# A change to a kernel

A Trainium2 kernel in Tile. Each change is traced through the code before it is run; then its result is given, and at the end why.

## The inputs

From the reference program:

~~~python
D_MODEL = 1024
BATCH = 1
SEQ = 2048
DEPTH = 1
EPS = 1e-6
ML_HEADS = 4
ML_QK = 64
ML_V = 128
ML_CONV = 4
ML_CHUNK = 64
MLA_HEADS = 8
MLA_NOPE = 64
MLA_ROPE = 32
MLA_V = 64
MLA_Q_RANK = 256
MLA_KV_RANK = 128
ROPE_THETA = 10000.0
Q_BLOCK = 128
D_FF = 4 * D_MODEL
ML_WIDTH = ML_HEADS * ML_V
MLA_WIDTH = MLA_HEADS * MLA_V
MIX_WIDTH = ML_WIDTH + MLA_WIDTH
QK_COLS = 2 * ML_HEADS * ML_QK
GATE_COLS = 2 * ML_HEADS
IN_WIDTH = QK_COLS + 2 * ML_WIDTH + GATE_COLS + MLA_Q_RANK + MLA_KV_RANK + MLA_ROPE
kernel_name = 'hybrid_mlstm_mla_sandwich'
_drawn_inputs = setup_inputs
def setup_inputs(seed: int = 0) -> dict:
    key = jax.random.key(seed)
    ks = jax.random.split(key, 20)
    def nrm(k, shape, scale):
        return jax.random.normal(k, shape, jnp.float32) * scale
    def gain(k, shape):
        return 1.0 + 0.05 * jax.random.normal(k, shape, jnp.float32)
    x = nrm(ks[0], (BATCH, SEQ, D_MODEL), 1.0)
    positions = jnp.broadcast_to(jnp.arange(SEQ, dtype=jnp.int32), (BATCH, SEQ))
    b_gates = jnp.concatenate([nrm(ks[3], (DEPTH, ML_HEADS), 0.1),
                               3.0 + nrm(ks[4], (DEPTH, ML_HEADS), 0.1)], axis=-1)
    return {
        'x': x,
        'positions': positions,
        'norm_pre_mix': gain(ks[1], (DEPTH, D_MODEL)),
        'w_in': nrm(ks[2], (DEPTH, D_MODEL, IN_WIDTH), D_MODEL ** -0.5),
        'b_gates': b_gates,
        'conv_w': nrm(ks[5], (DEPTH, ML_CONV, QK_COLS), ML_CONV ** -0.5),
        'conv_b': nrm(ks[6], (DEPTH, QK_COLS), 0.02),
        'ml_head_norm': gain(ks[7], (DEPTH, ML_WIDTH)),
        'q_norm': gain(ks[8], (DEPTH, MLA_Q_RANK)),
        'w_uq': nrm(ks[9], (DEPTH, MLA_Q_RANK, MLA_HEADS * (MLA_NOPE + MLA_ROPE)), MLA_Q_RANK ** -0.5),
        'kv_norm': gain(ks[10], (DEPTH, MLA_KV_RANK)),
        'w_ukv': nrm(ks[11], (DEPTH, MLA_KV_RANK, MLA_HEADS * (MLA_NOPE + MLA_V)), MLA_KV_RANK ** -0.5),
        'w_out': nrm(ks[12], (DEPTH, MIX_WIDTH, D_MODEL), MIX_WIDTH ** -0.5),
        'norm_post_mix': gain(ks[13], (DEPTH, D_MODEL)),
        'norm_pre_mlp': gain(ks[14], (DEPTH, D_MODEL)),
        'w_up': nrm(ks[15], (DEPTH, D_MODEL, D_FF), D_MODEL ** -0.5),
        'w_down': nrm(ks[16], (DEPTH, D_FF, D_MODEL), D_FF ** -0.5),
        'norm_post_mlp': gain(ks[17], (DEPTH, D_MODEL)),
    }
def setup_inputs(seed=0):
    import zlib
    import numpy as np
    out = dict(_drawn_inputs(seed))
    spreads = {}
    factors = {'conv_b': 22.158, 'q_norm': 8.0, 'kv_norm': 4.139, 'ml_head_norm': 8.0}
    for name, (base, spread) in spreads.items():
        noise = np.random.default_rng([zlib.crc32(name.encode()), seed]).standard_normal(out[name].shape)
        drawn = base * np.exp(spread * noise) if base else spread * noise
        out[name] = jnp.asarray(drawn.astype(out[name].dtype))
    for name, factor in factors.items():
        out[name] = (out[name] * factor).astype(out[name].dtype)
    return out
~~~

## The kernel

This version passes the check below. Parts that the changes do not touch are left out, as marked.

~~~python
import math
from contextlib import ExitStack
import numpy as np
import concourse.bass as bass
import concourse.tile as tile
from concourse import mybir
from concourse._compat import with_exitstack
F32 = mybir.dt.float32
F32R = mybir.dt.float32r
I32 = mybir.dt.int32
AF = mybir.ActivationFunctionType
ALU = mybir.AluOpType
AX = mybir.AxisListType
P = 128
SEQ = 2048
DM = 1024
KD = DM // P
TB = 512
NB = SEQ // TB
NT = SEQ // P
EPS = 1e-6
DFF = 4096
NH = 8
QSCALE2 = 96.0
NEG = -3.0e38
XDB = 3
C_CONVW, C_CONVB, C_GPRE, C_HN, C_QN, C_KVN, C_N = 0, 16, 20, 28, 32, 34, 35
K_ID, K_MASK, K_MASKT, K_INV, K_OFF, K_N = 0, 128, 640, 768, 769, 770
R_BG, R_POST, R_PRE, R_POSTM, R_N = 0, 8, 8 + DM, 8 + 2 * DM, 8 + 3 * DM
INV_FREQ_BITS = [
# ... lines 31 to 36 left out
ROUND_MAGIC = float(1.5 * 2**23)
def f32(ap):
    return ap.bitcast(F32)
@with_exitstack
def trunk(ctx: ExitStack, tc: tile.TileContext, x, xT, pos, wu, uqw, ukw, uvw, wout, wup, wdn, cols, rows, consts, out, dbg=None):
    nc = tc.nc
    PSUM = bass.MemoryType.PSUM
    DRAM = bass.MemoryType.DRAM
    vec, act, pool, pe = nc.vector, nc.scalar, nc.gpsimd, nc.tensor
    dma = nc.sync.dma_start
    def mm3(o, ah, al, bh, bl, start, stop):
        pe.matmul(o, ah, bh, start=start, stop=False)
        pe.matmul(o, ah, bl, start=False, stop=False)
        pe.matmul(o, al, bh, start=False, stop=stop)
    def sb(stack, name, bufs, side="left"):
        return stack.enter_context(tc.tile_pool(name=name, bufs=bufs, side=side, reuse_waits="tile"))
    def pp(stack, name, bufs, side="left"):
        return stack.enter_context(tc.tile_pool(name=name, bufs=bufs, side=side, space=PSUM, reuse_waits="tile"))
    top = ctx.enter_context(tc.tile_pool(name="top", bufs=1))
    dram = ctx.enter_context(tc.tile_pool(name="dram", bufs=1, space=DRAM))
    cst = top.tile([P, K_N], F32, tag="cst", name="cst")
    col = top.tile([P, C_N], F32, tag="col", name="col")
# ... lines 59 to 61 left out
    ones = top.tile([P, P], F32, tag="ones", name="ones")
    zeros = top.tile([16, P], F32, tag="zeros", name="zeros")
    mhalf = top.tile([P, 8], F32, tag="mhalf", name="mhalf")
    hT = dram.tile([DM, SEQ], F32, tag="hT", name="hT")
    krd = dram.tile([64, SEQ], F32, tag="krd", name="krd")
    trigd = dram.tile([64, SEQ], F32, tag="trigd", name="trigd")
    cd = dram.tile([3 * P, SEQ], F32, tag="cd", name="cd")
    sumd = dram.tile([NH, SEQ], F32, tag="sumd", name="sumd")
    recd = dram.tile([NH, SEQ], F32, tag="recd", name="recd")
    x1d = dram.tile([SEQ, DM], F32, tag="x1d", name="x1d")
    x1Td = dram.tile([DM, SEQ // 2], F32, tag="x1Td", name="x1Td")
    phr = ExitStack()
    b1 = sb(phr, "b1", 1, "right")
    b2 = sb(phr, "b2", 2, "right")
    ps1 = pp(phr, "ps1", 1, "right")
    ph = ExitStack()
    xp = sb(ph, "xp", 1)
    ld = sb(ph, "ld", 3)
    wp = sb(ph, "wp", 5)
    e2 = sb(ph, "e2", 2)
    psm = pp(ph, "psm", 2)
    dma(col, cols)
    def wload(b, u):
        wr = ld.tile([P, 1024], F32, tag="wr", name=f"wr{b}_{u}")
        dma(wr, wu[u])
        return wr
    def wsplit(b, u, wr):
        h = wp.tile([P, 1024], F32R, tag="wh", name=f"wh{b}_{u}")
        l = wp.tile([P, 1024], F32R, tag="wl", name=f"wl{b}_{u}")
        for e in range(2 if b == 0 and u == 0 else 1):
            s = slice(e * 512, e * 512 + 512) if b == 0 and u == 0 else slice(0, 1024)
            act.copy(h[:, s], wr[:, s])
            vec.tensor_tensor(l[:, s], wr[:, s], f32(h[:, s]), ALU.subtract)
        return h, l
    def xsplit(b):
        xh, xl = [], []
        for k in range(KD):
            xr = ld.tile([P, TB], F32, tag="xr", name=f"xr{b}_{k}")
            dma(xr, xT[k * P : (k + 1) * P, b * TB : (b + 1) * TB])
            bufs = 2 if k < XDB else 1
            h = xp.tile([P, TB], F32R, tag=f"xh{k}", name=f"xh{b}_{k}", bufs=bufs)
            l = xp.tile([P, TB], F32R, tag=f"xl{k}", name=f"xl{b}_{k}", bufs=bufs)
            g = col[:, C_GPRE + k : C_GPRE + k + 1]
            act.activation(h, xr, AF.Copy, scale=g)
            vec.scalar_tensor_tensor(l, xr, g, f32(h), ALU.mult, ALU.subtract)
            xh.append(h)
            xl.append(l)
        return xh, xl
    first = wload(0, 0)
    xs = xsplit(0)
    dma(cst, consts)
    vec.memset(ones, 1.0)
    vec.memset(zeros, 0.0)
    vec.memset(mhalf, -0.5)
    bg = b1.tile([P, 8], F32, tag="bg", name="bg")
    dma(bg, rows[:, R_BG : R_BG + 8].broadcast_to((P, 8)))
    halo = b1.tile([P, 4, 3], F32, tag="halo", name="halo")
    vec.memset(halo, 0.0)
    mrow = b1.tile([1, 20], F32, tag="mrow", name="mrow")
    vec.memset(mrow[:, 16:20], 0.0)
    cst8 = [b1.tile([P, 2, 129], F32, tag=f"C{p}", name=f"C{p}") for p in range(2)]
    for p in range(2):
        pool.memset(cst8[p], 0.0)
    vext = b1.tile([P, 4, 4, 129], F32, tag="vext", name="vext")
    pool.memset(vext[:, :, :, 128:129], 1.0)
    qbd = b1.tile([P, 2, 2, TB], F32, tag="qbd", name="qbd")
    pool.memset(qbd[0:64, :, 1], 0.0)
    pool.memset(qbd[64:128, :, 0], 0.0)
    def bcast_stat(ss, n, mul, add, nm):
        ms = e2.tile([P, n], F32, tag=f"ms{n}", name=f"ms{nm}")
        vec.tensor_scalar(ms, ss, mul, add, ALU.mult, ALU.add)
        rs = e2.tile([P, n], F32, tag=f"rs{n}", name=f"rs{nm}")
        pool.tensor_tensor(rs, ms, mhalf[:, :n], ALU.pow)
        pt = ps1.tile([P, 512], F32, tag="tr", name=f"pt{nm}")
        pe.transpose(pt[:n, :P], rs, ident)
        rr = e2.tile([n, P], F32, tag=f"rr{n}", name=f"rr{nm}")
        vec.tensor_copy(rr, pt[:n, :P])
        dd = dram.tile([1, n * P], F32, tag=f"dd{nm}", name=f"dd{nm}")
        dma(dd.rearrange("o (n p) -> (o n) p", p=P), rr)
        return rs, dd
    def xstats(b):
        ss = e2.tile([P, 4], F32, tag="ssx", name=f"ssx{b}")
        for t in range(4):
            xt = ld.tile([P, DM], F32, tag="wr", name=f"xt{b}_{t}")
            dma(xt, x[(b * 4 + t) * P : (b * 4 + t + 1) * P, :])
            act.activation(xt, xt, AF.Square, accum_out=ss[:, t : t + 1])
        rs, dd = bcast_stat(ss, 4, 1.0 / DM, EPS, f"x{b}")
        bc = e2.tile([P, TB], F32, tag="rsbc", name=f"rsbc{b}")
        dma(bc, dd.broadcast_to((P, TB)))
        return rs, bc
    def rope_tables():
        inv = cst[:, K_INV : K_INV + 1]
        off = cst[:, K_OFF : K_OFF + 1]
        off2 = b1.tile([P, 1], F32, tag="off2", name="off2")
        vec.tensor_scalar(off2, off, 2 * math.pi, None, ALU.mult)
        for q in range(2):
            pi = e2.tile([P, 512], I32, tag="raw", name=f"pi{q}")
            ang = e2.tile([P, 512], F32, tag="cy", name=f"ang{q}")
            kk = e2.tile([P, 512], F32, tag="cth", name=f"kk{q}")
# ... lines 161 to 177 left out
    for b in range(NB):
        rs_x, rs_bc = st_x[b]
        t0 = b * TB
        xh, xl = xs
        def mtile(u, wr=None):
            h, l = wsplit(b, u, wr if wr is not None else wload(b, u))
            ps = psm.tile([P, TB], F32, tag="mm", name=f"mm{b}_{u}")
            for k in range(KD):
                s = slice(k * P, (k + 1) * P)
                mm3(ps, h[:, s], l[:, s], xh[k], xl[k], k == 0, k == KD - 1)
            return ps
        ps = mtile(0, first if b == 0 else None)
        G = e2.tile([P, TB], F32, tag="G", name=f"G{b}", bufs=1)
        vec.tensor_tensor(G, ps, rs_bc, ALU.mult)
        dma(krd[:, t0 : t0 + TB], G[64:128, :])
        gp = ps1.tile([P, 512], F32, tag="tr", name=f"gp{b}")
        for c in range(4):
            pe.transpose(gp[:, c * 8 : c * 8 + 8], G[0:8, c * P : (c + 1) * P], ident[0:8, 0:8])
        gt = b2.tile([P, 4, 8], F32, tag="gt", name=f"gt{b}")
        vec.tensor_tensor(gt, gp[:, 0:32].rearrange("p (c e) -> p c e", e=8), bg.rearrange("p (o e) -> p o e", o=1).broadcast_to((P, 4, 8)), ALU.add)
        st = b2.tile([P, 2, 4, 4], F32, tag="st", name=f"st{b}")
        vec.tensor_copy(st[:, 0], gt[:, :, 0:4])
        fg = gt[:, :, 4:8]
        sm = b2.tile([P, 6, 4, 4], F32, tag="sm", name=f"sm{b}")
        a_, T_, z_, z2, p_, mf = (sm[:, i] for i in range(6))
        vec.scalar_tensor_tensor(a_, fg, -1.0, fg, ALU.mult, ALU.max)
        act.activation(T_, a_, AF.Tanh, scale=0.5)
        vec.tensor_scalar(z_, T_, 3.0, None, ALU.add)
# ... lines 206 to 214 left out
        rp_ = ps1.tile([P, 512], F32, tag="tr", name=f"rp{b}")
        for i in range(2):
            pe.transpose(rp_[0:16, i * P : (i + 1) * P], st[:, i].rearrange("p c h -> p (c h)"), ident)
        R = b2.tile([16, 9, P], F32, tag="R", name=f"R{b}", bufs=1)
# ... lines 219 to 224 left out
        bea = b2.tile([16, 2], F32, tag="bea", name=f"bea{b}")
        vec.tensor_copy(bea[:, 0:1], rb[:, 127:128])
        vec.tensor_tensor(bea[:, 1:2], rb[:, 127:128], rcm[:, 127:128], ALU.add)
        tp = ps1.tile([P, 512], F32, tag="tr", name=f"tp{b}")
        for i in range(2):
            pe.transpose(tp[0:1, i * 16 : i * 16 + 16], bea[:, i : i + 1], ident[0:16, 0:16])
        rw1 = b2.tile([1, 5, 4, 4], F32, tag="rw1", name=f"rw1{b}")
# ... lines 232 to 241 left out
        tp2 = ps1.tile([P, 512], F32, tag="tr", name=f"tp2{b}")
# ... lines 243 to 245 left out
        mc = b2.tile([16, 2], F32, tag="mc", name=f"mc{b}")
        vec.tensor_copy(mc, tp2[0:16, 0:2])
        sp = b2.tile([P, 4, 2], F32, tag="sp", name=f"sp{b}")
# ... lines 249 to 255 left out
        act.activation(rem, rm, AF.Exp, scale=-1.0)
        act.activation(rkw, ru, AF.Exp, bias=mc[:, 1:2])
        wd = dram.tile([2, 16, P], F32, tag=f"wd{b}", name=f"wd{b}")
        dma(wd[0], rw)
        dma(wd[1], riw)
        tp3 = ps1.tile([P, 512], F32, tag="tr", name=f"tp3{b}")
        for i, r in enumerate((ru, rem, rkw)):
            pe.transpose(tp3[:, i * 16 : i * 16 + 16], r, ident[0:16, 0:16])
        tm = b2.tile([P, 3, 4, 4], F32, tag="tm", name=f"tm{b}")
        vec.tensor_copy(tm, tp3[:, 0:48].rearrange("p (a c h) -> p a c h", a=3, c=4))
        kT = b2.tile([P, 2, TB], F32, tag="kT", name=f"kT{b}", bufs=1)
        for t in range(4):
            ps = mtile(1 + t)
            raw = e2.tile([P, TB + 3], F32, tag="raw", name=f"raw{b}_{t}")
# ... lines 270 to 272 left out
            y = e2.tile([P, TB], F32, tag="cy", name=f"cy{b}_{t}")
            th = e2.tile([P, TB], F32, tag="cth", name=f"cth{b}_{t}")
# ... lines 275 to 286 left out
        for c in range(4):
            ps = psm.tile([P, TB], F32, tag="mm", name=f"mv{b}_{c}")
            s = slice(c * P, (c + 1) * P)
            for k in range(KD):
                h, l = vu[k // 2]
                m = slice((k % 2) * 512, (k % 2) * 512 + 512)
                mm3(ps, xh[k][:, s], xl[k][:, s], h[:, m], l[:, m], k == 0, k == KD - 1)
            act.activation(vext[:, c, :, 0:128], ps.rearrange("p (h e) -> p h e", h=4), AF.Copy, scale=rs_x[:, c : c + 1])
        if b + 1 < NB:
            st_x[b + 1] = xstats(b + 1)
        gate = b2.tile([P, 4, TB], F32, tag="gate", name=f"gate{b}", bufs=1)
        for h in range(4):
            ps = mtile(9 + h)
            vec.tensor_tensor(gate[:, h], ps, rs_bc, ALU.mult)
            act.activation(gate[:, h], gate[:, h], AF.Tanh, scale=0.5)
            vec.tensor_scalar(gate[:, h], gate[:, h], 1.0, col[:, C_HN + h : C_HN + h + 1], ALU.add, ALU.mult)
        ssp = ps1.tile([P, 512], F32, tag="tr", name=f"ssp{b}")
        cc = e2.tile([P, 3, TB], F32, tag="cc", name=f"cc{b}", bufs=1)
        for i in range(3):
            ps = mtile(13 + i)
            vec.tensor_tensor(cc[:, i], ps, rs_bc, ALU.mult)
            sq = e2.tile([P, TB], F32, tag="cth", name=f"sq{b}_{i}")
            act.activation(sq, cc[:, i], AF.Square)
            for c in range(4):
                pe.matmul(ssp[:, i * 4 + c : i * 4 + c + 1], sq[:, c * P : (c + 1) * P], ones[:, 0:1], start=True, stop=True)
        ssc = e2.tile([P, 12], F32, tag="ssc", name=f"ssc{b}")
        vec.tensor_copy(ssc, ssp[:, 0:12])
        ss8 = e2.tile([P, 8], F32, tag="ss8", name=f"ss8{b}")
        vec.tensor_tensor(ss8[:, 0:4], ssc[:, 0:4], ssc[:, 4:8], ALU.add)
        vec.tensor_scalar(ss8[:, 0:4], ss8[:, 0:4], QSCALE2 / 256, QSCALE2 * EPS, ALU.mult, ALU.add)
        vec.tensor_scalar(ss8[:, 4:8], ssc[:, 8:12], 1.0 / 128, EPS, ALU.mult, ALU.add)
        _, dd = bcast_stat(ss8, 8, 1.0, 0.0, f"c{b}")
        cbc = e2.tile([P, 2, TB], F32, tag="cbc", name=f"cbc{b}", bufs=1)
        dma(cbc.rearrange("p a t -> p (a t)"), dd.broadcast_to((P, 2 * TB)))
        for i in range(3):
            pool.tensor_tensor(cc[:, i], cc[:, i], cbc[:, i // 2], ALU.mult)
        dma(cd[:, t0 : t0 + TB].rearrange("(i p) t -> p i t", p=P), cc)
        if b + 1 < NB:
            xs = xsplit(b + 1)
        if b == 0:
            rope_tables()
        if b == NB - 1:
            ph.close()
        for c in range(4):
            cs = slice(c * P, (c + 1) * P)
            sps = ps1.tile([P, 4, P], F32, tag="S", name=f"S{b}_{c}", bufs=2)
            for p in range(2):
                pe.matmul(sps[:, 2 * p : 2 * p + 2], kT[:, p, cs], qbd[:, p, :, cs], start=True, stop=True)
            E = b2.tile([P, 4, P], F32, tag="E", name=f"E{b}_{c}")
            dma(
# ... lines 337 to 339 left out
            iwbc = b2.tile([P, 2, P], F32, tag="iwbc", name=f"iwbc{b}_{c}")
# ... lines 341 to 349 left out
            qs = b2.tile([P, 2, P], F32, tag="qs", name=f"qs{b}_{c}")
# ... lines 351 to 353 left out
            num = ps1.tile([P, 2, 512], F32, tag="num", name=f"num{b}_{c}")
# ... lines 355 to 358 left out
            kt = ps1.tile([P, 2, P], F32, tag="kv", name=f"kt{b}_{c}")
            for p in range(2):
                pe.transpose(kt[:, p], kT[:, p, cs], ident)
            kw = b2.tile([P, 2, 2, 64], F32, tag="kw", name=f"kw{b}_{c}")
# ... lines 363 to 366 left out
            for p in range(2):
                kv = ps1.tile([P, 2, 129], F32, tag="kv", name=f"kv{b}_{c}_{p}")
                pe.matmul(kv, kw[:, p], vext[:, c, 2 * p : 2 * p + 2], start=True, stop=True)
                for hh in range(2):
                    s = slice(hh * 64, hh * 64 + 64)
                    vec.scalar_tensor_tensor(cst8[p][s, hh], cst8[p][s, hh], sp[s, c, p : p + 1], kv[s, hh], ALU.mult, ALU.add)
            numv = num[:, :, 0:258].rearrange("p q (e d) -> p q e d", e=2)
            sm2 = b2.tile([P, 5, 2, 2], F32, tag="sm2", name=f"sm2{b}_{c}")
            dp, d2, ssn, t2, rr = (sm2[:, i] for i in range(5))
            vec.tensor_tensor(dp, numv[:, :, :, 128], tm[:, 1, c].rearrange("p (q e) -> p q e", q=2), ALU.max)
            vec.scalar_tensor_tensor(dp, numv[:, :, :, 128], -1.0, dp, ALU.mult, ALU.max)
            jk = b2.tile([P, P], F32, tag="jk", name=f"jk{b}_{c}")
            for h in range(4):
                act.activation(jk, numv[:, h // 2, h % 2, 0:128], AF.Square, accum_out=ssn[:, h // 2, h % 2 : h % 2 + 1])
            vec.tensor_tensor(d2, dp, dp, ALU.mult)
            vec.tensor_scalar(d2, d2, 4 * EPS, None, ALU.mult)
            vec.scalar_tensor_tensor(t2, ssn, 4.0 / 128, d2, ALU.mult, ALU.add)
            pool.tensor_tensor(rr.rearrange("p q e -> p (q e)"), t2.rearrange("p q e -> p (q e)"), mhalf[:, 0:4], ALU.pow)
            hn = b2.tile([P, 2, 2, P], F32, tag="hn", name=f"hn{b}_{c}")
            for q in range(2):
                vec.tensor_tensor(hn[:, q], numv[:, q, :, 0:128], rr[:, q].rearrange("p (e o) -> p e o", o=1).broadcast_to((P, 2, P)), ALU.mult)
            ht = ps1.tile([P, 4, P], F32, tag="S", name=f"ht{b}_{c}", bufs=2)
            for h in range(4):
                pe.transpose(ht[:, h], hn[:, h // 2, h % 2], ident)
            ho = b2.tile([P, 4, P], F32, tag="ho", name=f"ho{b}_{c}")
            vec.tensor_tensor(ho, ht, gate[:, :, cs], ALU.mult)
            dma(hT[0:512, t0 + c * P : t0 + (c + 1) * P].rearrange("(h p) t -> p h t", p=P), ho)
    pa = ExitStack()
    pc = ExitStack()
    av = sb(pa, "av", 1)
    pq = pp(pa, "pq", 1)
    pm = pp(pa, "pm", 1)
    a1 = sb(pc, "a1", 1)
    a2 = sb(pc, "a2", 2)
    trig = a1.tile([P, SEQ], F32, tag="trig", name="trig")
    pool.memset(trig[0:64, :], 1.0)
    dma(trig[64:128, :], trigd)
    def split(nm, src, shape, pl, tag):
        raw = a2.tile(shape, F32, tag="tq", name=f"{nm}r")
        dma(raw, src)
        h = pl.tile(shape, F32R, tag=f"{tag}h", name=f"{nm}h")
        l = pl.tile(shape, F32R, tag=f"{tag}l", name=f"{nm}l")
        act.copy(h, raw)
        vec.tensor_tensor(l, raw, f32(h), ALU.subtract)
        return h, l
    Qh, Ql, Kh, Kl = [], [], [], []
    krt = []
    def qkset(s, pl):
        for lst, n, v in ((Qh, "Qh", None), (Ql, "Ql", 0.0), (Kh, "Kh", 1.0), (Kl, "Kl", 0.0)):
            t = pl.tile([97, SEQ], F32R, tag=f"{n}{s}", name=f"{n}{s}")
            if v is not None:
                pool.memset(f32(t[96:97, :]), v)
            lst.append(t)
    ch, cl = {}, {}
    ukh, ukl = split("uk", ukw, [P, 512], a1, "uk")
    qkset(0, av)
    for b in range(NB):
        bs = slice(b * TB, (b + 1) * TB)
        for i in (2, 0, 1):
            raw = a2.tile([P, TB], F32, tag="tr", name=f"craw{b}_{i}")
            dma(raw, cd[i * P : (i + 1) * P, b * TB : (b + 1) * TB])
            h = a1.tile([P, TB], F32R, tag=f"ch{i}_{b}", name=f"ch{i}_{b}")
            l = a1.tile([P, TB], F32R, tag=f"cl{i}_{b}", name=f"cl{i}_{b}")
            g = col[:, C_QN + i : C_QN + i + 1]
            act.activation(h, raw, AF.Copy, scale=g)
            vec.scalar_tensor_tensor(l, raw, g, f32(h), ALU.mult, ALU.subtract)
            ch[i, b], cl[i, b] = h, l
        G = a2.tile([P, TB], F32, tag="tq", name=f"kG{b}")
        dma(G[64:128, :], krd[:, bs])
        t1 = a2.tile([P, TB], F32, tag="tr", name=f"kt1{b}")
        vec.tensor_tensor(t1[64:96], G[64:96], trig[64:96, bs], ALU.mult)
        vec.tensor_tensor(G[64:96], G[96:128], trig[96:128, bs], ALU.mult)
        pool.tensor_tensor(t1[64:96], t1[64:96], G[64:96], ALU.add)
        act.copy(Kh[0][64:96, bs], t1[64:96])
        vec.tensor_tensor(Kl[0][64:96, bs], t1[64:96], f32(Kh[0][64:96, bs]), ALU.subtract)
    uvh, uvl = split("uv", uvw, [P, 512], a1, "uv")
    Vh = av.tile([P, NT, 4, 66], F32R, tag="Vh", name="Vh")
    Vl = av.tile([P, NT, 4, 66], F32R, tag="Vl", name="Vl")
    pool.memset(f32(Vh[:, :, :, 64:66]), 1.0)
    pool.memset(f32(Vl[:, :, :, 64:66]), 0.0)
    def vpair(g, t):
        m = slice(g * 256, g * 256 + 256)
        ps = pq.tile([P, 2, 256], F32, tag="q", name=f"v{g}_{t}")
        for d in range(2):
            b, o = (t + d) // 4, ((t + d) % 4) * P
            mm3(ps[:, d], ch[2, b][:, o : o + P], cl[2, b][:, o : o + P], uvh[:, m], uvl[:, m], True, True)
        pv = ps.rearrange("p d (h e) -> p d h e", h=4)
        act.copy(Vh[:, t : t + 2, :, 0:64], pv)
        vec.tensor_tensor(Vl[:, t : t + 2, :, 0:64], pv, f32(Vh[:, t : t + 2, :, 0:64]), ALU.subtract)
    uq = {}
    def prep_q(h, b):
        s = h % 2
        if b == 0:
            uq[h] = split(f"uq{h}", uqw[h], [P, 256], a2, "uq")
        uh, ul = uq[h]
        bs = slice(b * TB, (b + 1) * TB)
        ps = pq.tile([P, TB], F32, tag="q", name=f"qq{h}_{b}")
        for k in range(2):
            mm3(ps, uh[:, k * P : (k + 1) * P], ul[:, k * P : (k + 1) * P], ch[k, b], cl[k, b], k == 0, k == 1)
        tq = a2.tile([P, TB], F32, tag="tq", name=f"tq{h}_{b}")
        tr = a2.tile([P, TB], F32, tag="tr", name=f"tr{h}_{b}")
        vec.tensor_tensor(tq[0:96], ps[0:96], trig[0:96, bs], ALU.mult)
        vec.tensor_tensor(tr[64:96], ps[96:128], trig[96:128, bs], ALU.mult)
        pool.tensor_tensor(tq[64:96], tq[64:96], tr[64:96], ALU.add)
        act.copy(Qh[s][0:96, bs], tq[0:96])
        vec.tensor_tensor(Ql[s][0:96, bs], tq[0:96], f32(Qh[s][0:96, bs]), ALU.subtract)
    def prep_k(h, b):
        s = h % 2
        bs = slice(b * TB, (b + 1) * TB)
        ps = pq.tile([P, TB], F32, tag="q", name=f"kk{h}_{b}")
        m = slice(h * 64, h * 64 + 64)
        mm3(ps[0:64], ukh[:, m], ukl[:, m], ch[2, b], cl[2, b], True, True)
        act.copy(Kh[s][0:64, bs], ps[0:64])
        vec.tensor_tensor(Kl[s][0:64, bs], ps[0:64], f32(Kh[s][0:64, bs]), ALU.subtract)
    mps = {}
    mpools = [pm]
    def max_piece(h, qb, j, kb):
        s = h % 2
        if (j, kb) == (0, 0):
            mps[h, qb] = a2.tile([P, 4, 4], F32, tag="mp", name=f"mp{h}_{qb}")
        mp = mps[h, qb]
        q0 = qb * TB + j * P
        n = TB if kb < qb else (j + 1) * P
        ps = mpools[(j + kb) % len(mpools)].tile([P, TB], F32, tag="m", name=f"m{h}_{qb}_{j}_{kb}")
        pe.matmul(ps[:, :n], Qh[s][0:96, q0 : q0 + P], Kh[s][0:96, kb * TB : kb * TB + n], start=True, stop=True)
        if kb < qb:
            vec.tensor_reduce(mp[:, j, kb : kb + 1], ps, axis=AX.X, op=ALU.max)
        else:
            jk = a2.tile([P, TB], F32, tag="jk", name=f"jk{h}_{qb}_{j}", bufs=1)
            vec.tensor_tensor_reduce(
                out=jk[:, :n], in0=ps[:, :n], in1=maskneg[:, 512 - n :], op0=ALU.add, op1=ALU.max, scale=1.0, scalar=NEG,
                accum_out=mp[:, j, kb : kb + 1],
            )
    def max_end(h, qb):
        s = h % 2
        mx = a2.tile([P, 4], F32, tag="mx", name=f"mx{h}_{qb}")
        vec.tensor_reduce(mx, mps[h, qb][:, :, 0 : qb + 1], axis=AX.X, op=ALU.max)
        pt = pq.tile([P, TB], F32, tag="q", name=f"mt{h}_{qb}")
        pe.transpose(pt[0:4, 0:P], mx, ident)
        mr = a2.tile([4, P], F32, tag="mr", name=f"mr{h}_{qb}")
        vec.tensor_copy(mr, pt[0:4, 0:P])
        mw = a2.tile([97, TB], F32, tag="mw", name=f"mw{h}_{qb}", bufs=1)
        for j in range(4):
            dma(mw[96:97, j * P : (j + 1) * P], mr[j : j + 1, :])
        act.activation(Qh[s][96:97, qb * TB : (qb + 1) * TB], mw[96:97], AF.Copy, scale=-1.0)
    def fillers(h):
        f = []
        for b in range(NB):
            f.append(lambda b=b: prep_k(h, b))
            f.append(lambda b=b: prep_q(h, b))
        for qb in range(NB):
            for j in range(4):
                for kb in range(qb + 1):
                    f.append(lambda qb=qb, j=j, kb=kb: max_piece(h, qb, j, kb))
            f.append(lambda qb=qb: max_end(h, qb))
        return f
    f0 = fillers(0)
    for f in f0[:8]:
        f()
    for t in range(0, NT, 2):
        vpair(0, t)
    for f in f0[8:]:
        f()
    phr.close()
    pr = ExitStack()
    ar = sb(pr, "ar", 1, "right")
    ar2 = sb(pr, "ar2", 2, "right")
    pm2 = pp(pr, "pm2", 1, "right")
    pS = pp(pr, "pS", 3, "right")
    po = pp(pr, "po", 2, "right")
    mpools.append(pm2)
    qkset(1, ar)
    for b in range(NB):
        bs = slice(b * TB, (b + 1) * TB)
        act.copy(Kh[1][64:96, bs], f32(Kh[0][64:96, bs]))
        act.copy(Kl[1][64:96, bs], f32(Kl[0][64:96, bs]))
    def attend(h, qb, fill):
        s, hv = h % 2, h % 4
        o = po.tile([P, TB], F32, tag="o", name=f"o{h}_{qb}")
        last = 4 * qb + 3
        late = []
        def step(kt):
            j = max(0, kt - 4 * qb)
            n = TB - j * P
            q0, k0 = qb * TB + j * P, kt * P
            S = pS.tile([P, TB], F32, tag="S", name=f"S{h}_{qb}_{kt}")
            qs, ks = slice(q0, q0 + n), slice(k0, k0 + P)
            mm3(S[:, :n], Kh[s][:, ks], Kl[s][:, ks], Qh[s][:, qs], Ql[s][:, qs], True, True)
            if kt >= 4 * qb:
                vec.tensor_tensor(S[:, 0:P], S[:, 0:P], maskT, ALU.add)
            p = ar2.tile([P, TB], F32, tag="p", name=f"p{h}_{qb}_{kt}")
            hi = ar2.tile([P, TB], F32R, tag="ph", name=f"ph{h}_{qb}_{kt}", bufs=4)
            lo = ar2.tile([P, TB], F32R, tag="pl", name=f"pl{h}_{qb}_{kt}", bufs=4)
            act.activation(hi[:, :n], S[:, :n], AF.Exp)
            act.activation(p[:, :n], S[:, :n], AF.Exp)
            (pool if kt % 4 == 3 else vec).tensor_tensor(lo[:, :n], p[:, :n], f32(hi[:, :n]), ALU.subtract)
            def pv():
                oo = o[0:66, j * P :]
                pe.matmul(oo, Vh[:, kt, hv, :], hi[:, :n], start=(kt == 0), stop=False)
                pe.matmul(oo, Vl[:, kt, hv, :], hi[:, :n], start=False, stop=False)
                pe.matmul(oo, Vh[:, kt, hv, :], lo[:, :n], start=False, stop=(kt == last))
            return pv
        def end():
            ot = ar2.tile([65, TB], F32, tag="ot", name=f"ot{h}_{qb}")
            act.copy(ot, o[0:65])
            bs = slice(qb * TB, (qb + 1) * TB)
            dma(hT[512 + h * 64 : 576 + h * 64, bs], ot[0:64])
            dma(sumd[h : h + 1, bs], ot[64:65])
        for kt in range(last + 1):
            yield step(kt), (end if kt == last else None)
    LAG = 2
    late = []
    def drain(n):
        while len(late) > n:
            pv, end = late.pop(0)
            pv()
            if end is not None:
                end()
    for h in range(NH):
        fill = fillers(h + 1) if h + 1 < NH else []
        if h == 4:
            fill = [lambda t=t: vpair(1, t) for t in range(4, NT, 2)] + fill
        total, done, n = len(fill), 0, 0
        for qb in range(NB):
            for item in attend(h, qb, fill):
                late.append(item)
                n += 1
                want = min(total, -(-total * n // 38))
                while done < want:
                    fill[done]()
                    done += 1
                drain(LAG)
        if h == 3:
            drain(0)
            for t in range(0, 4, 2):
                vpair(1, t)
        if h == NH - 1:
            drain(0)
        if h >= 1 or h == NH - 1:
            for g in ([h - 1] if h < NH - 1 else [h - 1, h]):
                sm = ar2.tile([P, 16], F32, tag="rsm", name=f"rsm{g}")
                dma(sm, sumd[g].rearrange("(p e) -> p e", e=16))
                vec.reciprocal(sm, sm)
                dma(recd[g].rearrange("(p e) -> p e", e=16), sm)
# ... lines 611 to 613 left out
    if dbg == "p2":
        for i in range(4):
            nc.sync.dma_start(out[i * 512 : (i + 1) * 512].rearrange("r d -> (r d)"), hT[i * 256 : (i + 1) * 256].rearrange("r d -> (r d)"))
        nc.sync.dma_start(out[0:16].rearrange("r d -> (r d)"), recd.rearrange("r d -> (r d)"))
        return
    HB = SEQ // 2
    FC = 2
    NF = DFF // P
    mlp = sb(ctx, "mlp", 1)
    x1h = [[mlp.tile([P, TB], F32R, tag=f"x1h{k}_{s}", name=f"x1h{k}_{s}") for s in range(2)] for k in range(KD)]
    x1l = [[mlp.tile([P, TB], F32R, tag=f"x1l{k}_{s}", name=f"x1l{k}_{s}") for s in range(2)] for k in range(KD)]
    ss2 = mlp.tile([P, NT], F32, tag="ss2", name="ss2")
    gcol = mlp.tile([P, KD], F32, tag="gcol", name="gcol")
    nc.sync.dma_start(gcol, rows[:, R_PRE : R_PRE + DM].rearrange("o (k p) -> p (o k)", p=P))
    with ExitStack() as ph:
# ... lines 629 to 632 left out
        gpost = o1.tile([P, DM], F32, tag="gpost", name="gpost")
        nc.sync.dma_start(gpost, rows[:, R_POST : R_POST + DM].broadcast_to((P, DM)))
        woh, wol = [], []
        def load_wo(k):
            raw = o2.tile([P, DM], F32, tag="wor", name=f"wor{k}")
            nc.sync.dma_start(raw, wout[k * P : (k + 1) * P, :])
            h = o1.tile([P, DM], F32R, tag=f"woh{k}", name=f"woh{k}")
            l = o1.tile([P, DM], F32R, tag=f"wol{k}", name=f"wol{k}")
            act.copy(h, raw)
            vec.tensor_tensor(l, raw, f32(h), ALU.subtract)
            woh.append(h)
            wol.append(l)
        GT = 2
        for blk in range(NB):
            x1s = []
            for gi in range(4 // GT):
# ... lines 649 to 651 left out
                pss = [pmm.tile([P, 2, 512], F32, tag="mm", name=f"op{t0}_{t}") for t in range(GT)]
                for k in range(KD):
                    if blk == 0 and gi == 0:
                        load_wo(k)
                    raw = o2.tile([P, n], F32, tag="hr", name=f"hr{t0}_{k}")
                    nc.sync.dma_start(raw, hT[k * P : (k + 1) * P, t0 : t0 + n])
                    if k >= 4:
                        rb = o2.tile([P, n], F32, tag="rb", name=f"rb{t0}_{k}")
# ... lines 660 to 663 left out
                    h = o1.tile([P, n], F32R, tag=f"hh{k}", name=f"hh{t0}_{k}")
                    l = o1.tile([P, n], F32R, tag=f"hl{k}", name=f"hl{t0}_{k}")
# ... lines 666 to 672 left out
                for t in range(GT):
                    ti = t0 // P + t
                    ps = pss[t].rearrange("p c d -> p (c d)")
                    sm = o2.tile([P, 4], F32, tag="osm", name=f"osm{ti}")
                    y1 = o2.tile([P, DM], F32, tag="y1", name=f"y1{ti}", bufs=1)
# ... lines 678 to 680 left out
                    xt = o2.tile([P, DM], F32, tag="xt", name=f"xt{ti}")
                    nc.sync.dma_start(xt, x[ti * P : (ti + 1) * P, :])
                    x1 = o1.tile([P, DM], F32, tag=f"x1{ti % 5}", name=f"x1{ti}")
# ... lines 684 to 688 left out
            for k in range(KD):
                pt = ptr.tile([P, 4, P], F32, tag="t", name=f"xtr{blk}_{k}")
# ... lines 691 to 697 left out
                else:
                    xg = o2.tile([P, TB], F32, tag="xg", name=f"xg{blk}_{k}")
# ... lines 700 to 705 left out
    with ExitStack() as ph:
# ... lines 707 to 711 left out
        gpm = m1.tile([P, DM], F32, tag="gpm", name="gpm")
        nc.sync.dma_start(gpm, rows[:, R_POSTM : R_POSTM + DM].broadcast_to((P, DM)))
        v2 = m1.tile([P, NT], F32, tag="v2", name="v2")
        vec.tensor_scalar(v2, ss2, 1.0 / DM, EPS, ALU.mult, ALU.add)
        vec.reciprocal(v2, v2)
        y = m1.tile([P, HB // P, DM], F32, tag="y", name="y")
        def weight(nm, src, tag, bufs):
            raw = m2.tile([P, DM], F32, tag="wr", name=f"{nm}r")
            nc.sync.dma_start(raw, src)
            h = m2.tile([P, DM], F32R, tag=f"{tag}h", name=f"{nm}h", bufs=bufs)
            l = m2.tile([P, DM], F32R, tag=f"{tag}l", name=f"{nm}l", bufs=bufs)
            act.copy(h, raw)
            vec.tensor_tensor(l, raw, f32(h), ALU.subtract)
            return h, l
        def up(hb, f):
            uh, ul = weight(f"u{hb}_{f}", wup[f], "u", 2)
            hh = m3.tile([P, HB], F32R, tag="hh", name=f"hh{hb}_{f}")
            hl = m3.tile([P, HB], F32R, tag="hl", name=f"hl{hb}_{f}")
            for s in range(2):
                ps = pu.tile([P, TB], F32, tag="u", name=f"pu{hb}_{f}_{s}")
# ... lines 732 to 734 left out
                r = m2.tile([P, TB], F32, tag="r", name=f"r{hb}_{f}_{s}")
# ... lines 736 to 741 left out
        def finish(hb, t):
            ti = hb * 8 + t
            sm = m2.tile([P, 4], F32, tag="fsm", name=f"fsm{ti}")
            jk = m2.tile([P, DM], F32, tag="wr", name=f"fj{ti}")
# ... lines 746 to 751 left out
            xt = m2.tile([P, DM], F32, tag="wr", name=f"fx{ti}")
# ... lines 753 to 756 left out
        for hb in range(2):
            if hb == 1:
                for k in range(KD):
                    for s in range(2):
                        raw = m2.tile([P, TB], F32, tag="r", name=f"xr{k}_{s}")
                        nc.sync.dma_start(raw, x1Td[k * P : (k + 1) * P, s * TB : (s + 1) * TB])
                        h = mlp.tile([P, TB], F32R, tag=f"x1h{k}_{s}", name=f"x1h{k}_{s}b")
                        l = mlp.tile([P, TB], F32R, tag=f"x1l{k}_{s}", name=f"x1l{k}_{s}b")
# ... lines 765 to 768 left out
            for c in range(NF // FC):
# ... lines 770 to 776 left out
                for t in range(HB // P):
                    ts = slice(t * P, (t + 1) * P)
                    for e in range(2):
                        m = slice(e * 512, e * 512 + 512)
                        ps = pd.tile([P, 512], F32, tag="d", name=f"pd{hb}_{c}_{t}_{e}")
# ... lines 782 to 793 left out
    def unit(c):
        return c.reshape(KD, P, P).transpose(1, 0, 2).reshape(P, KD * P)
# ... lines 796 to 810 left out
    uvw = np.ascontiguousarray(ukv[:, :, 64:].reshape(P, 512))
    wup = np.ascontiguousarray(a["w_up"][0].reshape(KD, P, DFF // P, P).transpose(2, 1, 0, 3).reshape(DFF // P, P, DM))
    def cv(v):
        return v.reshape(-1, P).T
# ... lines 815 to 842 left out
def build(arrays, dbg=None):
    import concourse.bacc as bacc
    nc = bacc.Bacc("TRN2", target_bir_lowering=False, num_devices=1)
    args = [
        nc.dram_tensor(f"in_{n}_dram", v.shape, mybir.dt.from_np(v.dtype), kind="ExternalInput").ap() for n, v in arrays.items()
    ]
    out = nc.dram_tensor("out_0_dram", (SEQ, DM), F32, kind="ExternalOutput").ap()
    with tile.TileContext(nc) as tc:
        trunk(tc, *args, out, dbg=dbg)
    return nc
def kernel(**inputs):
    from concourse.bass_utils import run_bass_kernel_spmd
    arrays = prepare(inputs)
    nc = build(arrays)
    r = run_bass_kernel_spmd(nc, [{f"in_{n}_dram": v for n, v in arrays.items()}], core_ids=[0])
    return r.results[0]["out_0_dram"].reshape(1, SEQ, DM)
~~~

## The check

Each version is built for the chip and then run in the instruction-level simulator with its race detector on. The run must end, and the outputs must be finite and agree with the reference within bounds. A version can fail by a data race, a semaphore race, a deadlock, NaN or inf, wrong values, a read of memory that it has not written, or a refusal by the build. The simulator fills memory that was never written with NaN and refuses most reads of bytes that still belong to an earlier tile. Tile gives a tile its slot at its first write; tiles of one tag take their slots in the order in which the code first writes them, while other ready work may be reordered; a deadlock over slots is found when the kernel is built. The race detector takes semaphore waits and drains, with what follows from them, as order. Queue order serves between TensorE's matmuls and transposes, except in the row-tile case below; on another engine it does not order a compute instruction's write after an earlier compute instruction's read, whatever the distance. It also counts as data races, when nothing orders them, two engines on one PSUM bank and 32-partition quadrant, reads included; two matmuls from different row tiles of one tiling mode into one bank and quadrant; and two Pool instructions in which different Q7 cores both read or both write the same 16 partitions, the cores being counted from each operand's start partition. A wait on an engine's compute instruction covers its earlier compute instructions. Most reads of SBUF or PSUM bytes last written under another tensor's name are refused, padding included.

## Change 1, to the kernel above

~~~diff
--- before.py
+++ after.py
@@ -63,9 +63,9 @@
     zeros = top.tile([16, P], F32, tag="zeros", name="zeros")
     mhalf = top.tile([P, 8], F32, tag="mhalf", name="mhalf")
     hT = dram.tile([DM, SEQ], F32, tag="hT", name="hT")
-    krd = dram.tile([64, SEQ], F32, tag="krd", name="krd")
+    krds = [dram.tile([64, TB], F32, tag=f"krd{b}", name=f"krd{b}") for b in range(NB)]
     trigd = dram.tile([64, SEQ], F32, tag="trigd", name="trigd")
-    cd = dram.tile([3 * P, SEQ], F32, tag="cd", name="cd")
+    cds = [dram.tile([3 * P, TB], F32, tag=f"cd{b}", name=f"cd{b}") for b in range(NB)]
     sumd = dram.tile([NH, SEQ], F32, tag="sumd", name="sumd")
     recd = dram.tile([NH, SEQ], F32, tag="recd", name="recd")
     x1d = dram.tile([SEQ, DM], F32, tag="x1d", name="x1d")
@@ -88,8 +88,8 @@
     def wsplit(b, u, wr):
         h = wp.tile([P, 1024], F32R, tag="wh", name=f"wh{b}_{u}")
         l = wp.tile([P, 1024], F32R, tag="wl", name=f"wl{b}_{u}")
-        for e in range(2 if b == 0 and u == 0 else 1):
-            s = slice(e * 512, e * 512 + 512) if b == 0 and u == 0 else slice(0, 1024)
+        for e in range(2 if b == 0 and u == 13 else 1):
+            s = slice(e * 512, e * 512 + 512) if b == 0 and u == 13 else slice(0, 1024)
             act.copy(h[:, s], wr[:, s])
             vec.tensor_tensor(l[:, s], wr[:, s], f32(h[:, s]), ALU.subtract)
         return h, l
@@ -107,7 +107,7 @@
             xh.append(h)
             xl.append(l)
         return xh, xl
-    first = wload(0, 0)
+    first = wload(0, 13)
     xs = xsplit(0)
     dma(cst, consts)
     vec.memset(ones, 1.0)
@@ -186,10 +186,31 @@
                 s = slice(k * P, (k + 1) * P)
                 mm3(ps, h[:, s], l[:, s], xh[k], xl[k], k == 0, k == KD - 1)
             return ps
-        ps = mtile(0, first if b == 0 else None)
+        ssp = ps1.tile([P, 512], F32, tag="tr", name=f"ssp{b}")
+        cc = e2.tile([P, 3, TB], F32, tag="cc", name=f"cc{b}", bufs=1)
+        for i in range(3):
+            ps = mtile(13 + i, first if b == 0 and i == 0 else None)
+            vec.tensor_tensor(cc[:, i], ps, rs_bc, ALU.mult)
+            sq = e2.tile([P, TB], F32, tag="cth", name=f"sq{b}_{i}")
+            act.activation(sq, cc[:, i], AF.Square)
+            for c in range(4):
+                pe.matmul(ssp[:, i * 4 + c : i * 4 + c + 1], sq[:, c * P : (c + 1) * P], ones[:, 0:1], start=True, stop=True)
+        ssc = e2.tile([P, 12], F32, tag="ssc", name=f"ssc{b}")
+        vec.tensor_copy(ssc, ssp[:, 0:12])
+        ss8 = e2.tile([P, 8], F32, tag="ss8", name=f"ss8{b}")
+        vec.tensor_tensor(ss8[:, 0:4], ssc[:, 0:4], ssc[:, 4:8], ALU.add)
+        vec.tensor_scalar(ss8[:, 0:4], ss8[:, 0:4], QSCALE2 / 256, QSCALE2 * EPS, ALU.mult, ALU.add)
+        vec.tensor_scalar(ss8[:, 4:8], ssc[:, 8:12], 1.0 / 128, EPS, ALU.mult, ALU.add)
+        _, dd = bcast_stat(ss8, 8, 1.0, 0.0, f"c{b}")
+        cbc = e2.tile([P, 2, TB], F32, tag="cbc", name=f"cbc{b}", bufs=1)
+        dma(cbc.rearrange("p a t -> p (a t)"), dd.broadcast_to((P, 2 * TB)))
+        for i in range(3):
+            vec.scalar_tensor_tensor(cc[:, i], cc[:, i], col[:, C_QN + i : C_QN + i + 1], cbc[:, i // 2], ALU.mult, ALU.mult)
+        dma(cds[b].rearrange("(i p) t -> p i t", p=P), cc)
+        ps = mtile(0)
         G = e2.tile([P, TB], F32, tag="G", name=f"G{b}", bufs=1)
         vec.tensor_tensor(G, ps, rs_bc, ALU.mult)
-        dma(krd[:, t0 : t0 + TB], G[64:128, :])
+        dma(krds[b], G[64:128, :])
         gp = ps1.tile([P, 512], F32, tag="tr", name=f"gp{b}")
         for c in range(4):
             pe.transpose(gp[:, c * 8 : c * 8 + 8], G[0:8, c * P : (c + 1) * P], ident[0:8, 0:8])
@@ -300,27 +321,6 @@
             vec.tensor_tensor(gate[:, h], ps, rs_bc, ALU.mult)
             act.activation(gate[:, h], gate[:, h], AF.Tanh, scale=0.5)
             vec.tensor_scalar(gate[:, h], gate[:, h], 1.0, col[:, C_HN + h : C_HN + h + 1], ALU.add, ALU.mult)
-        ssp = ps1.tile([P, 512], F32, tag="tr", name=f"ssp{b}")
-        cc = e2.tile([P, 3, TB], F32, tag="cc", name=f"cc{b}", bufs=1)
-        for i in range(3):
-            ps = mtile(13 + i)
-            vec.tensor_tensor(cc[:, i], ps, rs_bc, ALU.mult)
-            sq = e2.tile([P, TB], F32, tag="cth", name=f"sq{b}_{i}")
-            act.activation(sq, cc[:, i], AF.Square)
-            for c in range(4):
-                pe.matmul(ssp[:, i * 4 + c : i * 4 + c + 1], sq[:, c * P : (c + 1) * P], ones[:, 0:1], start=True, stop=True)
-        ssc = e2.tile([P, 12], F32, tag="ssc", name=f"ssc{b}")
-        vec.tensor_copy(ssc, ssp[:, 0:12])
-        ss8 = e2.tile([P, 8], F32, tag="ss8", name=f"ss8{b}")
-        vec.tensor_tensor(ss8[:, 0:4], ssc[:, 0:4], ssc[:, 4:8], ALU.add)
-        vec.tensor_scalar(ss8[:, 0:4], ss8[:, 0:4], QSCALE2 / 256, QSCALE2 * EPS, ALU.mult, ALU.add)
-        vec.tensor_scalar(ss8[:, 4:8], ssc[:, 8:12], 1.0 / 128, EPS, ALU.mult, ALU.add)
-        _, dd = bcast_stat(ss8, 8, 1.0, 0.0, f"c{b}")
-        cbc = e2.tile([P, 2, TB], F32, tag="cbc", name=f"cbc{b}", bufs=1)
-        dma(cbc.rearrange("p a t -> p (a t)"), dd.broadcast_to((P, 2 * TB)))
-        for i in range(3):
-            pool.tensor_tensor(cc[:, i], cc[:, i], cbc[:, i // 2], ALU.mult)
-        dma(cd[:, t0 : t0 + TB].rearrange("(i p) t -> p i t", p=P), cc)
         if b + 1 < NB:
             xs = xsplit(b + 1)
         if b == 0:
@@ -375,7 +375,7 @@
             dp, d2, ssn, t2, rr = (sm2[:, i] for i in range(5))
             vec.tensor_tensor(dp, numv[:, :, :, 128], tm[:, 1, c].rearrange("p (q e) -> p q e", q=2), ALU.max)
             vec.scalar_tensor_tensor(dp, numv[:, :, :, 128], -1.0, dp, ALU.mult, ALU.max)
-            jk = b2.tile([P, P], F32, tag="jk", name=f"jk{b}_{c}")
+            jk = b2.tile([P, P], F32, tag="jk", name=f"jk{b}_{c}", bufs=1)
             for h in range(4):
                 act.activation(jk, numv[:, h // 2, h % 2, 0:128], AF.Square, accum_out=ssn[:, h // 2, h % 2 : h % 2 + 1])
             vec.tensor_tensor(d2, dp, dp, ALU.mult)
@@ -388,7 +388,7 @@
             ht = ps1.tile([P, 4, P], F32, tag="S", name=f"ht{b}_{c}", bufs=2)
             for h in range(4):
                 pe.transpose(ht[:, h], hn[:, h // 2, h % 2], ident)
-            ho = b2.tile([P, 4, P], F32, tag="ho", name=f"ho{b}_{c}")
+            ho = b2.tile([P, 4, P], F32, tag="ho", name=f"ho{b}_{c}", bufs=1)
             vec.tensor_tensor(ho, ht, gate[:, :, cs], ALU.mult)
             dma(hT[0:512, t0 + c * P : t0 + (c + 1) * P].rearrange("(h p) t -> p h t", p=P), ho)
     pa = ExitStack()
@@ -419,27 +419,32 @@
             lst.append(t)
     ch, cl = {}, {}
     ukh, ukl = split("uk", ukw, [P, 512], a1, "uk")
+    uvh, uvl = split("uv", uvw, [P, 512], a1, "uv")
     qkset(0, av)
-    for b in range(NB):
+    def latents(b):
         bs = slice(b * TB, (b + 1) * TB)
         for i in (2, 0, 1):
-            raw = a2.tile([P, TB], F32, tag="tr", name=f"craw{b}_{i}")
-            dma(raw, cd[i * P : (i + 1) * P, b * TB : (b + 1) * TB])
+            raw = a2.tile([P, TB], F32, tag="craw", name=f"craw{b}_{i}")
+            dma(raw, cds[b][i * P : (i + 1) * P, :])
             h = a1.tile([P, TB], F32R, tag=f"ch{i}_{b}", name=f"ch{i}_{b}")
             l = a1.tile([P, TB], F32R, tag=f"cl{i}_{b}", name=f"cl{i}_{b}")
-            g = col[:, C_QN + i : C_QN + i + 1]
-            act.activation(h, raw, AF.Copy, scale=g)
-            vec.scalar_tensor_tensor(l, raw, g, f32(h), ALU.mult, ALU.subtract)
+            act.copy(h, raw)
+            pool.tensor_tensor(l, raw, f32(h), ALU.subtract)
             ch[i, b], cl[i, b] = h, l
         G = a2.tile([P, TB], F32, tag="tq", name=f"kG{b}")
-        dma(G[64:128, :], krd[:, bs])
+        dma(G[64:128, :], krds[b])
         t1 = a2.tile([P, TB], F32, tag="tr", name=f"kt1{b}")
         vec.tensor_tensor(t1[64:96], G[64:96], trig[64:96, bs], ALU.mult)
         vec.tensor_tensor(G[64:96], G[96:128], trig[96:128, bs], ALU.mult)
         pool.tensor_tensor(t1[64:96], t1[64:96], G[64:96], ALU.add)
         act.copy(Kh[0][64:96, bs], t1[64:96])
         vec.tensor_tensor(Kl[0][64:96, bs], t1[64:96], f32(Kh[0][64:96, bs]), ALU.subtract)
-    uvh, uvl = split("uv", uvw, [P, 512], a1, "uv")
+        if b > 0:
+            second_key(b)
+    def second_key(b):
+        bs = slice(b * TB, (b + 1) * TB)
+        act.copy(Kh[1][64:96, bs], f32(Kh[0][64:96, bs]))
+        pool.tensor_scalar(Kl[1][64:96, bs], f32(Kl[0][64:96, bs]), 1.0, 1.0, ALU.mult, ALU.mult)
     Vh = av.tile([P, NT, 4, 66], F32R, tag="Vh", name="Vh")
     Vl = av.tile([P, NT, 4, 66], F32R, tag="Vl", name="Vl")
     pool.memset(f32(Vh[:, :, :, 64:66]), 1.0)
@@ -492,7 +497,7 @@
         if kb < qb:
             vec.tensor_reduce(mp[:, j, kb : kb + 1], ps, axis=AX.X, op=ALU.max)
         else:
-            jk = a2.tile([P, TB], F32, tag="jk", name=f"jk{h}_{qb}_{j}", bufs=1)
+            jk = a2.tile([P, TB], mybir.dt.bfloat16, tag="jk", name=f"jk{h}_{qb}_{j}", bufs=1)
             vec.tensor_tensor_reduce(
                 out=jk[:, :n], in0=ps[:, :n], in1=maskneg[:, 512 - n :], op0=ALU.add, op1=ALU.max, scale=1.0, scalar=NEG,
                 accum_out=mp[:, j, kb : kb + 1],
@@ -509,24 +514,29 @@
         for j in range(4):
             dma(mw[96:97, j * P : (j + 1) * P], mr[j : j + 1, :])
         act.activation(Qh[s][96:97, qb * TB : (qb + 1) * TB], mw[96:97], AF.Copy, scale=-1.0)
-    def fillers(h):
-        f = []
-        for b in range(NB):
-            f.append(lambda b=b: prep_k(h, b))
-            f.append(lambda b=b: prep_q(h, b))
+    def block_items(h, qb):
+        f = [lambda: prep_k(h, qb), lambda: prep_q(h, qb)]
+        for j in range(4):
+            for kb in range(qb + 1):
+                f.append(lambda j=j, kb=kb: max_piece(h, qb, j, kb))
+        f.append(lambda: max_end(h, qb))
+        if h == 0:
+            f += [lambda t=t: vpair(0, t) for t in range(4 * qb, 4 * qb + 4, 2)]
+            f.insert(0, lambda: latents(qb))
+        return f
+    items, blocks = [], []
+    for h in range(NH):
         for qb in range(NB):
-            for j in range(4):
-                for kb in range(qb + 1):
-                    f.append(lambda qb=qb, j=j, kb=kb: max_piece(h, qb, j, kb))
-            f.append(lambda qb=qb: max_end(h, qb))
-        return f
-    f0 = fillers(0)
-    for f in f0[:8]:
-        f()
-    for t in range(0, NT, 2):
-        vpair(0, t)
-    for f in f0[8:]:
-        f()
+            n = len(blocks)
+            items += [(n, f) for f in block_items(h, qb)]
+            blocks += [(h, qb)] * (4 * qb + 4)
+    done = 0
+    def run_items(n):
+        nonlocal done
+        while done < len(items) and done < n:
+            items[done][1]()
+            done += 1
+    run_items(sum(1 for d, _ in items if d == 0))
     phr.close()
     pr = ExitStack()
     ar = sb(pr, "ar", 1, "right")
@@ -536,15 +546,11 @@
     po = pp(pr, "po", 2, "right")
     mpools.append(pm2)
     qkset(1, ar)
-    for b in range(NB):
-        bs = slice(b * TB, (b + 1) * TB)
-        act.copy(Kh[1][64:96, bs], f32(Kh[0][64:96, bs]))
-        act.copy(Kl[1][64:96, bs], f32(Kl[0][64:96, bs]))
-    def attend(h, qb, fill):
+    second_key(0)
+    def attend(h, qb):
         s, hv = h % 2, h % 4
         o = po.tile([P, TB], F32, tag="o", name=f"o{h}_{qb}")
         last = 4 * qb + 3
-        late = []
         def step(kt):
             j = max(0, kt - 4 * qb)
             n = TB - j * P
@@ -567,7 +573,7 @@
                 pe.matmul(oo, Vh[:, kt, hv, :], lo[:, :n], start=False, stop=(kt == last))
             return pv
         def end():
-            ot = ar2.tile([65, TB], F32, tag="ot", name=f"ot{h}_{qb}")
+            ot = ar2.tile([65, TB], F32, tag="ot", name=f"ot{h}_{qb}", bufs=1)
             act.copy(ot, o[0:65])
             bs = slice(qb * TB, (qb + 1) * TB)
             dma(hT[512 + h * 64 : 576 + h * 64, bs], ot[0:64])
@@ -582,32 +588,33 @@
             pv()
             if end is not None:
                 end()
+    def recips(h):
+        sm = ar2.tile([P, 16], F32, tag="rsm", name=f"rsm{h}")
+        dma(sm, sumd[h].rearrange("(p e) -> p e", e=16))
+        vec.reciprocal(sm, sm)
+        dma(recd[h].rearrange("(p e) -> p e", e=16), sm)
+    LEAD, PACE = 6, len(blocks) - 40
+    v2 = []
+    n, total, start = 0, len(items), done
     for h in range(NH):
-        fill = fillers(h + 1) if h + 1 < NH else []
-        if h == 4:
-            fill = [lambda t=t: vpair(1, t) for t in range(4, NT, 2)] + fill
-        total, done, n = len(fill), 0, 0
         for qb in range(NB):
-            for item in attend(h, qb, fill):
+            if h == 4 and qb == 0:
+                drain(0)
+                v2 = [lambda t=t: vpair(1, t) for t in range(0, NT, 2)]
+                v2.pop(0)()
+                v2.pop(0)()
+            for item in attend(h, qb):
                 late.append(item)
                 n += 1
-                want = min(total, -(-total * n // 38))
-                while done < want:
-                    fill[done]()
-                    done += 1
+                need = sum(1 for d, _ in items if d <= n + LEAD)
+                run_items(max(need, start + (total - start) * n // PACE))
+                if v2:
+                    v2.pop(0)()
                 drain(LAG)
-        if h == 3:
-            drain(0)
-            for t in range(0, 4, 2):
-                vpair(1, t)
-        if h == NH - 1:
-            drain(0)
-        if h >= 1 or h == NH - 1:
-            for g in ([h - 1] if h < NH - 1 else [h - 1, h]):
-                sm = ar2.tile([P, 16], F32, tag="rsm", name=f"rsm{g}")
-                dma(sm, sumd[g].rearrange("(p e) -> p e", e=16))
-                vec.reciprocal(sm, sm)
-                dma(recd[g].rearrange("(p e) -> p e", e=16), sm)
+        if h >= 1:
+            recips(h - 1)
+    drain(0)
+    recips(NH - 1)
     pr.close()
     pc.close()
     pa.close()
~~~

### Trace

1. The diff in order, without judgement.
   - DRAM: `krd` and `cd` become per-block `krds[b]` [64,512] and `cds[b]` [384,512].
   - `wsplit` and `first`: unit 13 replaces unit 0 as the preloaded unit that is split in halves.
   - The latent section (`ssp`, `cc`, `ss8`, `cbc`) moves ahead of `mtile(0)`. Its last multiply goes from Pool to Vector and now includes the gain.
   - `b2` tags `jk` and `ho`: 2 slots become 1.
   - `uv` split moves earlier. The latent loop becomes `latents(b)`, with a new tag `craw` in `a2`, the residual on Pool, and `second_key`.
   - `a2` tag `jk` becomes bfloat16.
   - `fillers` becomes `items`. Only block 0 runs before `phr.close()`.
   - `ot` goes to one slot, `recips` is factored out, and V for heads 4-7 is fed through `v2`.

2. Moved section, b=0. `first = wload(0, 13)` is consumed by `mtile(13 + i, first if b == 0 and i == 0 else None)`. That call passes u=13, so `wsplit` takes the two-half path: e=0 covers 0:512 and e=1 covers 512:1024, all of `h` and `l`. `mtile(0)` then loads `wu[0]` as `wr0_0`, a name not otherwise used. Units 14, 15 and 0 take the full path. No weight is lost.

3. Could the one-slot `tr` PSUM tag lock up? `ssp` is written by 12 one-column matmuls and read by `vec.tensor_copy(ssc, ssp[:, 0:12])`. Only after that does `bcast_stat` write `pt`, then `gp`, `rp_` and so on. Each tile's last reader is coded before the next tile's first write, and none of those readers needs the later tile. The 12 matmuls use `start=True` on disjoint columns with no accumulation, so the cleared bits do no harm. The slot cycle is free.

4. Gain algebra. `cc*g*cbc` uses `col[:, C_QN + i]`, columns 32, 33, 34, and 34 is `C_KVN`. `cbc[:, i // 2]` gives 0, 0, 1. `sq` reads `cc` before the gain is applied, so the statistic is unchanged. In `latents`, `act.copy(h, raw)` and `l = raw - h` split the same product as before, up to one rounding. In-place Vector use with two SBUF tensors and a [P,1] scalar, all starting at partition 0, is legal. The removed Pool multiply had ordered `cbc` before the store; now the Vector multiply reads `cbc` and writes `cc`, and the `cds[b]` store depends on that write.

5. DRAM names. `cds[b]` is written whole as (i p)=384 rows by 512, and is read at rows i*128 with all columns. `krds[b]` is written from `G[64:128]` and read into `G[64:128]`. Every block b=0..3 is stored in the main loop before any `latents` call.

6. `latents` and `Kh[1]`. Is `Kh[1]` indexed before it exists? `run_items(sum(... d == 0))` runs 10 items: latents(0), prep_k, prep_q, 4 max pieces, max_end, 2 vpairs. latents(0) skips `second_key` through `if b > 0`. After `qkset(1, ar)`, `second_key(0)` runs. latents(1) has d=4 and runs at n=1, where 4 ≤ 7. The list has length 2 by then. `run_items` is nested in `trunk`, so `nonlocal done` binds.

7. Is everything ready in time? Blocks start at d = 0, 4, 12, 24, 40 and so on. Items with d ≤ n+6 are run at step n, so d=12 is emitted by n=6 while `attend(0,2)` starts at n=13. d=24 is emitted by n=18 against 25, and d=280 by n=274 against 281. Row 96 of `Qh` (max_end) and `Vh` rows t=4qb..4qb+3 are in the same group, so no step reads an unwritten slice. `attend(0,0)` at kt 0..3 reads only columns 0:512, which block 0 wrote.

8. Do items run too far ahead, overwriting a set still to be read by same-parity heads? Items per head: 8+40+4=52; head 0 has 64. Total 428, start 10, PACE 280, so done is the larger of `need` and 10+418n/280. Head h+2 begins at index 64+52(h+1).
   - Head 2: index 116, needs done 117, n=72; head 0's steps end at n=40.
   - Head 5: index 272, n=177; head 3 ends at 160.
   - Head 6: index 324, n=211; head 4 ends at 200.
   - Head 7: index 376, n=246; head 5 ends at 240.
   
   The tightest margin is 6 steps. Lagging `pv` calls read only V, `hi` and `lo`, and S is computed inside `step`. No head's scores see the next owner's values.

9. `uq[h]`: two slots, loaded at b=0 and used through b=3. Head h+1's load follows all of head h's items. `mp` and `mw` are consumed by `max_end` inside their own group.

10. V for heads 4-7. `drain(0)` at h=4, qb=0 emits all pv of head 3. Then vpair(1,0) and vpair(1,2) fill tiles 0..3. Six more pops, one per step, write t=4..14. `attend(4,0)` uses kt 0..3, and `attend(4,1)` starts four steps later, when tiles 4..11 are coded. kt=12 comes far later. Head 0 likewise finds its `vpair(0, ...)` coded before use.

11. `recips(h - 1)` after head h: the last `end` of h-1 is drained at LAG 2 early in head h. The final `drain(0)` precedes `recips(7)`. All rows of `recd` are written.

12. Pool additions: `pool.tensor_tensor(l, raw, f32(h))` on 128 partitions and the `tensor_scalar` on 64:96; the add on 64:96 between them was on Pool before. All operands are in SBUF. Core counting differs between a start at 0 and one at 64, so could unordered neighbours clash? The Trainium skill (GPSIMD Engine Reference) warns that cores do not wait for each other between Pool instructions when one reads what another core wrote. Data hand-offs here: the add reads Vector products, and `tensor_scalar` reads `Kl[0]` written by Vector after the add. No Pool instruction reads a 128-partition Pool result shifted by a core. For mere partition sharing, `pool.memset(qbd[64:128, :, 0], 0.0)` beside full-width memsets, and `tq[64:96]` adds beside full-width `lo` subtracts, already form such pairs under this detector, so the ordering that Tile generates covers that kind. The new pairs differ only in position. A small remainder stays.

13. bfloat16 `jk`: an SBUF scratch output never read, while `accum_out` goes to fp32 `mp`. The op is a max, and even a rounded maximum would only shift the softmax, since numerator and `sumd` use the same row 96. 4-byte writes are required only for PSUM. Whether the builder objects to a 16-bit main output beside an fp32 accumulator is not stated; the accumulated destination itself is not low precision.

14. Space, attention phase, bytes per partition. top 3104+160+512+512+32=4320. av 4*8192+2*16896=66560. a1 8192+4096+4096+49152=65536. a2 2*(3*2048+2*1024+64+32+512)+1024+2048=20672. Left 157088. ar 32768, ar2 4096+8192+8192+2048+128=22656. Total 212512 against about 212,800: it fits by about 300, if the hidden lines 59-61 are views of `cst`.

15. Space, with `b1`/`b2` still open. b1 printed: 32+64+96+2112+8256+8192+32=18784. b2 printed: pairs 17024, singles 4608+4096+8192+512+2048=19456, together 36480. Sum 157088+55264=212352, leaving about 450 for unprinted tiles. The change here is +4096 (`craw`) −1024 −512 −2048 = +512 over a version that fits. Tiles in the left-out lines cannot be added up, so this stays open but small.

16. PSUM: pq 1, pm 1 with ps1's 6 banks, later pm2 1, pS 3, po 2. That is 8 either way. One-slot `ot`, `ho` and `b2` `jk` only wait on earlier DMAs or Scalar writes, none of which depends on the new tile.

17. Weighing. The riskiest new access is head h+2's `prep_k`/`prep_q` writing the set read by head h. The line `run_items(max(need, start + (total - start) * n // PACE))` closes it with a margin of at least six steps. What remains is the tight SBUF sum and the 16-bit scratch. No printed line leads to a failure, so the forecast is that the version passes.

Verdict before the run: it passes the check (chance of passing: 80 in 100).

### Result

The version passed the check.

## Why change 1 passed

A near version read memory that it had not written, or went out of bounds:

~~~text
RuntimeError: Attempt to read data for sbuf tensor Kh0_4195 (id: 622) accessed memory that's potentially conflicting with
  - xh3_2_2957 (line 102, id: 450)
~~~

From that version to this one:

~~~diff
--- before.py
+++ after.py
@@ -440,4 +440,10 @@
         act.copy(Kh[0][64:96, bs], t1[64:96])
         vec.tensor_tensor(Kl[0][64:96, bs], t1[64:96], f32(Kh[0][64:96, bs]), ALU.subtract)
+        if b > 0:
+            second_key(b)
+    def second_key(b):
+        bs = slice(b * TB, (b + 1) * TB)
+        act.copy(Kh[1][64:96, bs], f32(Kh[0][64:96, bs]))
+        pool.tensor_scalar(Kl[1][64:96, bs], f32(Kl[0][64:96, bs]), 1.0, 1.0, ALU.mult, ALU.mult)
     Vh = av.tile([P, NT, 4, 66], F32R, tag="Vh", name="Vh")
     Vl = av.tile([P, NT, 4, 66], F32R, tag="Vl", name="Vl")
@@ -541,8 +547,5 @@
     mpools.append(pm2)
     qkset(1, ar)
-    for b in range(NB):
-        bs = slice(b * TB, (b + 1) * TB)
-        act.copy(Kh[1][64:96, bs], f32(Kh[0][64:96, bs]))
-        act.copy(Kl[1][64:96, bs], f32(Kl[0][64:96, bs]))
+    second_key(0)
     def attend(h, qb):
         s, hv = h % 2, h % 4
~~~

The easiest place to break was the copy of the shared rope rows 64:96 from head 0's key set into head 1's. The change runs only the items with d == 0 before `phr.close()`. At `qkset(1, ar)`, `latents(0)` alone has written `Kh[0][64:96, 0:512]`. Columns 512 to 2047 of those rows wait for `latents(1)` to `latents(3)`, which first run inside the attention loop.

The near version kept `for b in range(NB):` right after `qkset(1, ar)`. Its `act.copy(Kh[1][64:96, bs], f32(Kh[0][64:96, bs]))` for b=1 reads columns of `Kh0` that nothing has written. The message names a read of `Kh0` and the earlier tile `xh3_2`, whose bytes still lie there. That b=1 is the trip refused is likely; the message gives no slice.

This version calls `second_key(0)` there, when only block 0 exists. For later blocks, `if b > 0:` with `second_key(b)` ends `latents(b)`, after the writes of `Kh[0][64:96, bs]` and `Kl[0][64:96, bs]`. By then `Kh[1]` exists, since `latents(1)` runs at n=1.

The rule, that most reads of bytes last written under another tensor's name are refused, comes from the check and the message. The order comes from the code. The kernel before the change was safe because its block loop wrote all four blocks first.

On a chip. No chip run of this version is shown, and a pass in the simulator leaves that open.

The trace in hindsight. Step 6 decided it: 10 items before `phr.close()`, then `second_key(0)`, with blocks 1 to 3 copied inside `latents`. It asked only whether `Kh[1]` exists, not whether the `Kh[0]` source is written, and step 17 ranked the pacing of head h+2 as the riskiest access instead.

Step 8 is false at "Head 6: index 324, n=211": 418*211//280 is 314, so done is 324 and that item waits for n=212. The tightest margin, 246 against 240, stands.

Step 12 rested partly on a guess about Tile's ordering of Pool pairs, step 13 left the builder's view of the bfloat16 scratch open, and steps 14 and 15 depended on left-out lines. The pass settles those doubts for the build and the simulator only.

To carry over. When a producer loop is split into per-block items that run later, check every bulk read of its output left at the old place, and confirm that each block's slice is written before that read.
